# A change to a kernel

A Trainium2 kernel in raw Bass. Each change is traced through the code before it is run; then its result is given, and at the end why.

## The inputs

From the reference program:

~~~python
D_MODEL = 1024
BATCH = 1
SEQ = 512
DEPTH = 2
HEAD_DIM = 64
RET_HEADS = 8
DIL_HEADS = 8
SB_HEADS = D_MODEL // HEAD_DIM
RET_WIDTH = RET_HEADS * HEAD_DIM
DIL_WIDTH = DIL_HEADS * HEAD_DIM
SB_WIDTH = SB_HEADS * HEAD_DIM
HYB_IN = 4 * RET_WIDTH + 3 * DIL_WIDTH
D_FF = 2816
BLOCK = 128
RET_CHUNK = 128
RET_ROPE_THETA = 10000.0
ROPE_THETA = 500000.0
ROPE_DIM = HEAD_DIM // 4
DILATED_PATTERNS = ((128, 1), (512, 4), (2048, 16))
NORM_EPS = 1e-6
GN_EPS = 1e-5
N_EVEN = (DEPTH + 1) // 2
N_ODD = DEPTH // 2
MIX_WIDTH = D_MODEL
POOL_WIDTH = D_MODEL // 2
POOL_WINDOWS = (2, 4, 8, 16)
POOL_GROUPS = len(POOL_WINDOWS)
POOL_GC = POOL_WIDTH // POOL_GROUPS
NSA_HEADS = (MIX_WIDTH - POOL_WIDTH) // HEAD_DIM
KV_GROUPS = 2
HEADS_PER_GROUP = NSA_HEADS // KV_GROUPS
N_BRANCH = 3
CMP_LEN = 32
CMP_STRIDE = 16
SEL_LEN = 64
SEL_TOPN = 16
WINDOW = 512
Q_BLOCK = 128
D_FF_2 = 4 * D_MODEL
ROPE_THETA_2 = 10000.0
EPS = 1e-6
NEG = -1e30
FORCED_SCORE = 1e4
def setup_inputs(seed=0):
    out = dict(first_inputs(seed))
    for name, value in second_inputs(seed + 1).items():
        if name != "x":
            out[name + "_2"] = value
    return out
def setup_inputs(seed=0):
    import zlib
    import numpy as np
    out = dict(_drawn_inputs(seed))
    spreads = {}
    factors = {'ffn1_norm': 3.903,
     'ffn2_norm': 5.185,
     'ret_gn': 6.666,
     'final_norm': 2.67,
     'b_mod_2': 2.736,
     'norm1_2': 6.794,
     'q_norm_2': 8.0,
     'k_norm_2': 8.0}
    for name, (base, spread) in spreads.items():
        noise = np.random.default_rng([zlib.crc32(name.encode()), seed]).standard_normal(out[name].shape)
        drawn = base * np.exp(spread * noise) if base else spread * noise
        out[name] = __import__('jax').numpy.asarray(drawn.astype(out[name].dtype))
    for name, factor in factors.items():
        out[name] = (out[name] * factor).astype(out[name].dtype)
    return out
~~~

## The kernel

This version passes the check below. Parts that the changes do not touch are left out, as marked.

~~~python
from contextlib import ExitStack
import numpy as np
import concourse.bass as bass
from concourse import mybir
ACT = mybir.ActivationFunctionType
ALU = mybir.AluOpType
F32 = mybir.dt.float32
F32R = mybir.dt.float32r
I32 = mybir.dt.int32
X = mybir.AxisListType.X
S = 512
D = 1024
KD = 8
NFF = 22
NFF2 = 32
CUT = 24
NEG = -1e30
UNIT = 2048
NUNIT = 70
# ... lines 20 to 25 stand in the diff
SMALL = 1024
P_FFN1N, P_MIXN, P_FFN2N, P_FINAL = 0, 16, 32, 48
P_N1, P_N2, P_BMOD, P_PSC, P_C, P_PE = 56, 72, 88, 184, 192, 200
P_COLS = 328
class Count:
    def __init__(self, sem):
        self.sem, self.value = sem, 0
class Queued:
    def __init__(self, engine, issue):
        self.engine, self.issue, self.count, self.step = engine, issue, None, 1
    def then_inc(self, count, step=1):
        self.count, self.step = count, step
        count.value += step
        self.engine.newest = (count.sem, count.value)
        return self.engine.newest
    def play(self, e):
        i = self.issue(e)
        if self.count is not None:
            i.then_inc(self.count.sem, self.step)
class Engine:
    def __init__(self):
        self.queue, self.newest = [], None
    def wait(self, *marks):
        for m in marks:
            if isinstance(m, list):
                self.wait(*m)
            elif m is not None:
                self.put(lambda e, m=m: e.wait_ge(*m))
# ... lines 54 to 56 left out
    def dma(self, count, dst, src):
        return self.put(lambda e: e.dma_start(dst, src)).then_inc(count, 16)
    def mm(self, out, lhsT, rhs, start=True, stop=True):
        return self.put(lambda e: e.matmul(out, lhsT, rhs, start=start, stop=stop))
    def three(self, out, ah, al, bh, bl, start=True, stop=True):
        self.mm(out, ah, bh, start=start, stop=False)
        self.mm(out, ah, bl, start=False, stop=False)
        return self.mm(out, al, bh, start=False, stop=stop)
# ... lines 65 to 70 left out
    def tt(self, out, a, b, op):
        return self.put(lambda e: e.tensor_tensor(out, a, b, op))
    def ts(self, out, a, s, op, s2=None, op2=None):
        if op2 is None:
            return self.put(lambda e: e.tensor_scalar(out, a, s, None, op))
        return self.put(lambda e: e.tensor_scalar(out, a, s, s2, op, op2))
    def stt(self, out, a, s, b, op, op2):
        return self.put(lambda e: e.scalar_tensor_tensor(out=out, in0=a, scalar=s, in1=b, op0=op, op1=op2))
# ... lines 79 to 88 left out
    def fill(self, out, v):
        return self.put(lambda e: e.memset(out, v))
# ... lines 91 to 93 left out
class Marks(dict):
    def __missing__(self, key):
        return None
def f(ap):
    return ap.bitcast(F32)
def tokens(j, n=128):
    return slice(128 * j, 128 * j + n)
def half_rows(par):
    return slice(64 * par, 64 * par + 64), slice(64 - 64 * par, 128 - 64 * par)
def run(gen, *others):
    debt, n = [0.0] * len(others), 0
    while True:
# ... lines 106 to 110 left out
        for i, (g, rate, start) in enumerate(others):
            if n > start:
                debt[i] += rate
            while debt[i] >= 1:
                debt[i] -= 1
                next(g, None)
def chain(*gens):
    for g in gens:
        yield from g
def drain(gen):
    for _ in gen:
        pass
def queue_all(nc, ctx, dram, upto):
    pe, act, dve, pool, sp = (Engine() for _ in range(5))
    def sem(name):
        return Count(ctx.enter_context(nc.semaphore(name)))
    s_dense, s_turn, s_score, s_weigh = sem("s_dense"), sem("s_turn"), sem("s_score"), sem("s_weigh")
    s_cmp, s_sums, s_spread = sem("s_cmp"), sem("s_sums"), sem("s_spread")
# ... lines 129 to 135 stand in the diff
    s_heads, s_dve = sem("s_heads"), sem("s_dve")
    s_sum = sem("s_sum")
    s_scaled, s_kept, s_window, s_fill = sem("s_scaled"), sem("s_kept"), sem("s_window"), sem("s_fill")
    s_raw = [sem(f"s_raw{i}") for i in range(NRAW)]
    s_mod = [sem(f"s_mod{i}") for i in range(2)]
    s_in = iter([sem(f"s_in{i}") for i in range(60)])
    s_out = [sem(f"s_out{i}") for i in range(KD)]
    base = (nc.sbuf_base + 31) // 32 * 32
    size = (nc.sbuf_usable_end - base) // 32 * 32 - 64
    ctx.enter_context(nc.sbuf_tensor("arena", [128, size // 4], F32))
    psum = [ctx.enter_context(nc.psum_tensor(f"bank{i}", [128, 512], F32)) for i in range(8)]
    used = 0
    def fix(name, shape, dt=F32):
        nonlocal used
# ... lines 150 to 156 left out
    res = [fix(f"x{m}", [128, 512]) for m in range(KD)]
    ident = fix("ident", [128, 128])
    onesr = fix("ones", [128, 128], F32R)
    ones = f(onesr[:, :])
    par = fix("par", [128, P_COLS])
# ... lines 162 to 166 left out
    h_var, h_rs, h_rt = (fix(n, [128, 32]) for n in ("var", "rs", "rt"))
    rt2 = fix("rt2", [128, 32])
    R = fix("R", [128, 512])
# ... lines 170 to 174 left out
    n_acc, n_sq = [fix("n_acc", [128, 512])], [[fix(f"n_sq{i}", [128, 512]) for i in range(2)]]
    rc, ms, n_tmp = (fix(n, [128, 4]) for n in ("n_rc", "n_ms", "n_tmp"))
    units = base + used
    n_acc.append(at(64, "n2_acc", [128, 512]))
    n_sq.append([at(65 + i, f"n2_sq{i}", [128, 512]) for i in range(2)])
    rc2, ms2, n_tmp2 = (at(67 + i, n, [128, 4]) for i, n in enumerate(("n2_rc", "n2_ms", "n2_tmp")))
# ... lines 181 to 186 left out
    def rsqrt(out, v, tmp, v_ready):
        root = rt2[0:v.shape[0], 0:v.shape[1]]
        dve.wait(v_ready)
        guess = dve.ts(out.bitcast(I32), v.bitcast(I32), -0.5, ALU.mult, float(0x5F3759DF), ALU.add).then_inc(s_dve)
        dve.wait(guess)
        better = dve.tt(root, out, v, ALU.mult).then_inc(s_dve)
        for i in range(3):
            dve.wait(better)
            step = dve.stt(tmp, root, -0.5, out, ALU.mult, ALU.mult).then_inc(s_dve)
            dve.wait(step)
            if i < 2:
# ... lines 198 to 203 stand in the diff
        if i < w_blocks:
            sp.wait(w_low[i - NRAW])
            w_came[i] = sp.dma(s_raw[i % NRAW], w_raw[i % NRAW][:, :], dram["w"][i])
    def split(i):
        if i < w_blocks:
            raw, hi, lo = w_raw[i % NRAW], w_hi[i % NHL], w_lo[i % NHL]
            act.wait(w_came[i], w_done[i - NHL])
            w_high[i] = act.copy_as(hi[:, :], raw[:, :]).then_inc(s_high)
            dve.wait(w_high[i])
            w_low[i] = dve.tt(lo[:, :], raw[:, :], f(hi[:, :]), ALU.subtract).then_inc(s_low)
            fetch(i + NRAW)
    def take(n, splits=True):
        nonlocal w_pos
# ... lines 217 to 227 left out
    def tile_product(out, wh, wl, A, A_ready, k, start, stop, tok=None):
# ... lines 229 to 239 left out
        w_last = pe.mm(out, *low_product, start=False, stop=stop).then_inc(s_dense)
        return w_last
    def gemm_t(b, A, A_ready, ks, free):
        pe.wait(free)
        for i, k in enumerate(ks):
            wh, wl = take(1)
            tile_product(psum[b][:, :], wh, wl, A, A_ready, k, i == 0, i == len(ks) - 1)
            yield
        return w_last
# ... lines 249 to 271 left out
    def gemm_n(A, A_ready, free, each, first=False):
# ... lines 273 to 276 left out
    def tr(b, j, src, n=128):
        rows = src.shape[-1]
        return pe.turn(psum[b][0:rows, n * j:n * j + n], src, ident[0:n, 0:n])
    def parcol(col):
        return par[:, col:col + 1]
    def end():
        return [e.newest for e in (pe, act, dve, pool)]
    def prep(A, A_ready, m, gcol, x_ready, free):
        x, g = res[m][:, :], parcol(gcol + m)
        act.wait(x_ready, free)
        high = act.copy_as(A[m][0][:, :], x, scale=g).then_inc(s_high)
        dve.wait(high)
        low = dve.stt(A[m][1][:, :], x, g, f(A[m][0][:, :]), ALU.mult, ALU.subtract).then_inc(s_low)
        A_ready[m, "high"], A_ready[m] = high, low
        add_square(0, m, x, x_ready)
    R_ready = R_used = spread_done = None
# ... lines 293 to 329 stand in the diff
    def ffn1(place, A, A_ready, after_x, before, banks, mods_done):
        nonlocal R_used
        H, H_ready = place_h[place], Marks()
        tg = [at(60 + i, f"tg{i}_{w_pos}", [128, 512]) for i in range(2)]
        tu = [at(62 + i, f"tu{i}_{w_pos}", [128, 512]) for i in range(2)]
# ... lines 335 to 355 stand in the diff
            if j > 17:
                act.wait(mods_done)
            high[j] = act.copy_as(H[j][0][:, :], u[:, :]).then_inc(s_high)
# ... lines 359 to 364 stand in the diff
            down = yield from gemm_t(4 + m % 2, H, H_ready, range(NFF), added[m - 2])
            added[m] = residual(m, 4 + m % 2, 0.5, down)
            after_x(m, added[m], up)
        return [up_free[NFF - 1], added[7]]
    def modulate(todo, before, done):
        tag = f"{todo[0][0]}{todo[0][1]}"
        raw = [at(52 + 2 * i, f"mod_raw{i}_{tag}", [128, 1024]) for i in range(2)]
        total = at(56, "mod_acc" + tag, [128, 1024])
        h, l = (at(58 + i, f"mod_{'hl'[i]}_{tag}", [128, 512], F32R) for i in range(2))
        junk = at(69, "mod_junk" + tag, [128, 128])
        parts = [(lay, s, k) for lay, s in todo for k in range(KD)]
        came, mac = Marks(), Marks()
        def load(i):
            if i < len(parts):
                lay, s, k = parts[i]
                src = dram["w_mod"][lay, 128 * k:128 * k + 128, 1024 * s:1024 * s + 1024]
                sp.wait(mac[i - 2], before)
                came[i] = sp.dma(s_mod[i % 2], raw[i % 2][:, :], src)
# ... lines 383 to 386 left out
        for lay, s in todo:
            for k in range(KD):
                r, ck = raw[i % 2], cact[:, k:k + 1]
                dve.wait(came[i])
                if k == 0:
                    dve.wait(cact_ready, low)
                    mac[i] = dve.ts(total[:, :], r[:, :], ck, ALU.mult).then_inc(s_mac)
                else:
                    dve.wait(mac[i - 1])
                    mac[i] = dve.stt(total[:, :], r[:, :], ck, total[:, :], ALU.mult, ALU.add).then_inc(s_mac)
# ... lines 397 to 399 left out
            for q in range(2):
# ... lines 401 to 404 left out
                low = dve.tt(l[:, :], part, f(h[:, :]), ALU.subtract).then_inc(s_low)
# ... lines 406 to 409 left out
                product = pe.mm(psum[7][:, :], onesr[:, :], l[:, :], start=False).then_inc(s_spread)
                yield
                for e in range(4):
                    col = 48 * lay + 8 * s + 4 * q + e
                    dve.wait(product, column)
                    column = dve.ttr(junk[:, :], psum[7][:, tokens(e)], ident[:, :], 1.0, 0.0, ALU.mult,
                                     ALU.add, mod[:, col:col + 1]).then_inc(s_column)
# ... lines 417 to 419 left out
            ready = dve.tt(m, m, par[:, P_BMOD + cols:P_BMOD + cols + 8], ALU.add).then_inc(s_rot)
            if s in (1, 4):
# ... lines 422 to 424 left out
                plus = dve.ts(g, m, 1.0, ALU.add).then_inc(s_dve)
                dve.wait(plus)
                ready = dve.tt(g, g, par[:, n:n + 8], ALU.mult).then_inc(s_rot)
# ... lines 428 to 430 left out
    def stack(src, src_ready, j, b, free, q, k2, before):
        bank = psum[b]
        n = 64 * q.shape[1]
        pe.wait(src_ready, free)
        for p in range(n // 128):
            turned = tr(b, p, src[:, tokens(p)]).then_inc(s_turn)
# ... lines 437 to 440 left out
        for par in range(2):
            own, other = half_rows(par)
            high = act.copy_as(q[own, par::2, tok], bt[own]).then_inc(s_high)
            if k2 is not None:
                high = act.copy_as(k2[other, par::2, tok], bt[own]).then_inc(s_high)
        yield
        dve.wait(high, before)
        for par in range(2):
            own, other = half_rows(par)
            low = dve.tt(q[other, par::2, tok], bt[own], f(q[own, par::2, tok]), ALU.subtract).then_inc(s_low)
            if k2 is not None:
                low = dve.tt(k2[own, par::2, tok], bt[own], f(q[own, par::2, tok]), ALU.subtract).then_inc(s_low)
        yield
        return turned, low
    def stacks(tok, tok_ready, free, q, k2, turned, stacked, before, ahead=None):
# ... lines 456 to 461 left out
    def rotate(s, C, Sn, tmp, *ready):
# ... lines 463 to 472 left out
        return dve.tt(s, s, m.rearrange("p (h w) -> p h w", h=nh), ALU.add).then_inc(s_dve)
    def values(j, product, vh, vl, cols, rc, before):
        src = psum[j][:, cols]
        act.wait(product, before)
        if rc is None:
            high = act.copy_as(vh[:, j, :], src).then_inc(s_high)
            dve.wait(high)
            return dve.tt(vl[:, j, :], src, f(vh[:, j, :]), ALU.subtract).then_inc(s_low)
        r = rc[:, j:j + 1]
        high = act.copy_as(vh[:, j, :], src, scale=r).then_inc(s_high)
        dve.wait(high)
        return dve.stt(vl[:, j, :], src, r, f(vh[:, j, :]), ALU.mult, ALU.subtract).then_inc(s_low)
    def head_out(B, B_ready, k, h, b, product, before):
        src = psum[b][0:64, :]
        rows, _ = half_rows(h % 2)
        act.wait(product, before)
        high = act.copy_as(B[k][0][rows, :], src).then_inc(s_high)
        dve.wait(high, before)
        low = dve.tt(B[k][1][rows, :], src, f(B[k][0][rows, :]), ALU.subtract).then_inc(s_low)
# ... lines 492 to 501 left out
    def softmax(items, table, P, PT, banks, before):
        n = len(items)
        score, masked, prob, scaled, turned, high, low, weighed = (Marks() for _ in range(8))
        masked[-2], masked[-1], low[-2], low[-1] = (banks[b] for b in (2, 3, 4, 5))
        out_free = {6: banks[6], 7: banks[7]}
        def scores(i):
# ... lines 508 to 510 left out
            score[i] = pe.mm(psum[b][:, 0:it["n"]], it["q"], it["k2"], start=False).then_inc(s_score)
# ... lines 512 to 555 left out
    def retention(Q, K1, K2, V, qk_ready, v_ready, tri, d, done, before):
# ... lines 557 to 561 left out
        score, causal, high, low, weighed, turned, out, centred, var_ready = (Marks() for _ in range(9))
        averaged, squared = Marks(), Marks()
# ... lines 564 to 591 left out
        def copy_out(i):
            h, k = items[i]
            if k == 3:
                rows, _ = half_rows(h % 2)
# ... lines 596 to 603 left out
        def average(i):
            p, m = i // 8, h_mean[i // 8 % 2]
            if i % 8 == 7:
                dve.wait(turned[p], centred[p - 2])
                total = dve.reduce(m[:, 0:8], heads(psum[6][:, :]), ALU.add).then_inc(s_dve)
# ... lines 609 to 633 left out
    def hybrid(A, A_ready, B, B_ready, after_x, before, banks):
# ... lines 635 to 674 left out
        def scale_decay():
            if not rr_ready:
                dve.wait(rc_ready, rr_came, rope_r_came)
                for which in range(2):
                    for j in range(4):
                        t = dve.ts(rr[:, which, j, :], rr[:, which, j, :], rc[:, j:j + 1], ALU.mult).then_inc(s_dve)
# ... lines 681 to 684 left out
        for _ in range(16):
            next(g)
        rc_ready = stats([banks[1], R_ready])
        run(g)
        bg = rotated_stacks(64, rope_r, q_free, [banks[1], rc_ready], Q, None, q_turned, q_ready, before)
        run(gemm_n(A, A_ready, q_free, scaled(1, q_turned, k_free)), (bg, 1, 3))
        drain(bg)
        bg = rotated_stacks(64, rope_r, k_free, q_ready, K1, K2, k_turned, k_ready, before)
# ... lines 693 to 695 left out
        drain(bg)
# ... lines 697 to 701 left out
        gate = at(60, "ret_gate", [128, 4, 4, 128])
        gate_ready, gate_free = Marks(), Marks()
        def silu(j, product):
            act.wait(product, rc_ready, before)
            gate_free[j] = act.copy_as(gate[:, :, j, :], psum[j][:, :].rearrange("p (a e) -> p a e", a=4), ACT.Silu,
                                       scale=rc[:, j:j + 1]).then_inc(s_copy)
        run(gemm_n(A, A_ready, v_ready, silu), (ret, 1, 6))
        def scale_gate():
            dve.wait(gn_came)
            for j in range(4):
                dve.wait(gate_free[j])
# ... lines 713 to 721 left out
        bg = rotated_stacks(16, rope_d, dq_free, ret_done, Qd, None, q_turned, q_ready, ret_done)
        run(gemm_n(A, A_ready, dq_free, scaled_dil(q_turned, dk_free)), (bg, 1, 3))
        drain(bg)
        bg = rotated_stacks(16, rope_d, dk_free, q_ready, K1d, K2d, k_turned, k_ready, ret_done)
        B = [(at(56 + p, f"ret_out{p}h", [128, 512], F32R), at(60 + p, f"ret_out{p}l", [128, 512], F32R))
             for p in range(4)] + B[4:]
        def retained():
            dve.wait(ret_done)
            var = dve.ts(h_rs[:, :], h_var[:, :], 1.0 / 64, ALU.mult, 1e-5, ALU.add).then_inc(s_dve)
            rstd = rsqrt(h_var[:, :], h_rs[:, :], h_rt[:, :], var)
            low, gated = rstd, Marks()
            def gate_pair(p):
# ... lines 734 to 739 left out
                gated[p] = dve.tt(d[p][:, :], d[p][:, :], g, ALU.mult).then_inc(s_dve)
            gate_pair(0)
            yield
            for p in range(4):
# ... lines 744 to 746 left out
                pe.wait(gated[p], low)
                for j in range(4):
                    turned = tr(7, j, d[p][:, tokens(j)]).then_inc(s_turn)
# ... lines 750 to 754 left out
                low = dve.tt(B[p][1][:, :], psum[7][:, :], f(B[p][0][:, :]), ALU.subtract).then_inc(s_low)
# ... lines 756 to 764 left out
        drain(bg)
# ... lines 766 to 785 left out
        for _ in range(6):
            next(dense)
        banks = {2: v_ready[2], 3: v_ready[3], 4: k_ready, 5: k_ready, 6: k_ready, 7: B_ready[3]}
        before = [ret_done, k_turned[3], dil_table_came]
# ... lines 790 to 797 left out
    def stick(A, A_ready, B, B_ready, after_x, before, banks):
        over, strict = at(63, "sb_over", [128, 512]), small("sb_strict", 0, [128, 128])
        pool.wait(before)
        over_came = pool.dma(next(s_in), over[:, :], dram["sb_over"])
        strict_came = pool.dma(next(s_in), strict[:, :], dram["sb_strict"])
# ... lines 803 to 809 left out
        P = [at(53 + i, f"sb_p{i}", [128, 512]) for i in range(4)]
        PT = [(at(57 + 2 * i, f"sb_pt{i}h", [128, 512], F32R), at(58 + 2 * i, f"sb_pt{i}l", [128, 512], F32R))
              for i in range(3)]
        edge = [pool.fill(b[:, 511:512], 1.0).then_inc(s_fill) for b in N]
        items = []
        product, free, v_ready, k_split, vt_turned, parts = Marks(), Marks(), Marks(), Marks(), Marks(), []
        free[-2] = free[-1] = banks[0]
        score, stay, take, kept, scanned, times, turned, high, low, weighed = (Marks() for _ in range(10))
# ... lines 818 to 831 stand in the diff
            def q_low(par):
                dve.wait(high[par], score[last])
                free[bq] = dve.tt(Q[other[par], par, :], psum[bq % 2][own[par], :], f(Q[own[par], par, :]),
                                  ALU.subtract).then_inc(s_low)
            def k_copy():
                dve.wait(product[bk], R_ready, k_split[p - 1], before)
                free[bk] = dve.tt(kt[:, :], psum[bk % 2][:, :], R[:, :], ALU.mult).then_inc(s_qkv)
            def k_high(par):
                act.wait(free[bk], score[last])
                act.copy_as(K1[own[par], par, :], kt[own[par], :])
                high[par] = act.copy_as(K2[other[par], par, :], kt[own[par], :]).then_inc(s_high)
            def k_low(par):
                dve.wait(high[par], score[last])
                dve.tt(K1[other[par], par, :], kt[own[par], :], f(K1[own[par], par, :]), ALU.subtract)
                k_split[p] = dve.tt(K2[own[par], par, :], kt[own[par], :], f(K1[own[par], par, :]),
                                    ALU.subtract).then_inc(s_low)
            def v_copy():
                nonlocal R_used
                dve.wait(product[bv], vt_turned[p - 1])
                R_used = dve.tt(vt[:, :], psum[bv % 2][:, :], R[:, :], ALU.mult).then_inc(s_qkv)
            def v_turn():
                pe.wait(R_used)
                for j in range(4):
                    vt_turned[p] = tr(bv % 2, j, vt[:, tokens(j)]).then_inc(s_turn)
            rows = lambda v: v[:, :, :].rearrange("p a b -> p (a b)")
            def v_high():
                act.wait(vt_turned[p], weighed[last], before)
                high[0] = act.copy_as(rows(vh), psum[bv % 2][:, :]).then_inc(s_high)
            def v_low():
                dve.wait(high[0], weighed[last])
# ... lines 862 to 873 stand in the diff
            yield from product_and_parts(bv)
            parts.extend([[v_copy], [], [v_turn], [v_high], [v_low]])
            for hh in range(2):
                for j in range(4):
                    items.append(dict(p=p, hh=hh, j=j, n=128 * j + 128, out=6 + hh, v=(vh, vl),
                                      vc=slice(64 * hh, 64 * hh + 64), first=True, last=True))
        def product_and_parts(n):
            for _ in gemm_t(n % 2, A, A_ready, range(KD), free[n - 2]):
# ... lines 882 to 884 left out
        def next_part():
            if parts:
                part = parts.pop(0)
                if part:
                    part[0](*part[1:])
        def scores(i):
# ... lines 891 to 895 left out
            score[i] = pe.mm(psum[b][:, 0:n], q, pr["K2"][:, hh, 0:n], start=False).then_inc(s_score)
        def sig(i):
            n, j, b = items[i]["n"], items[i]["j"], 2 + i % 2
            act.wait(score[i], times[i - 3], edge, rs_ready)
            stay[i] = act.copy_as(N[i % 3][:, 512 - n:511], psum[b][:, 1:n], ACT.Sigmoid,
                                  scale=h_rs[:, 4 + j:5 + j]).then_inc(s_sig)
            act.wait(turned[i - 4])
            take[i] = act.copy_as(P[i % 4][:, 0:n], psum[b][:, 0:n], ACT.Sigmoid, scale=h_rs[:, j:j + 1]).then_inc(s_sig)
# ... lines 904 to 914 left out
        def turn(i):
            pe.wait(times[i], low[i - 2])
            for k in range(items[i]["n"] // 128):
                turned[i] = tr(4 + i % 2, k, P[i % 4][:, tokens(k)]).then_inc(s_turn)
# ... lines 919 to 922 left out
        def part_low(i):
            n, (h, l) = items[i]["n"], PT[i % 3]
            dve.wait(high[i])
            low[i] = dve.tt(l[:, 0:n], psum[4 + i % 2][:, 0:n], f(h[:, 0:n]), ALU.subtract).then_inc(s_low)
# ... lines 927 to 968 left out
    def operand2(A, A_ready, lay, which, before):
# ... lines 970 to 972 left out
        for m in range(KD):
            g = g2[:, 16 * lay + 8 * which + m:16 * lay + 8 * which + m + 1]
            shift, s = modcol(lay, 3 * which, m), tmp[m % 3]
            dve.wait(R_ready, low[m - 3], before)
            normed = dve.stt(s[:, :], res[m][:, :], g, R[:, :], ALU.mult, ALU.mult).then_inc(s_dve)
# ... lines 978 to 980 left out
            low[m] = dve.stt(A[m][1][:, :], s[:, :], shift, f(A[m][0][:, :]), ALU.add, ALU.subtract).then_inc(s_low)
            A_ready[m, "high"], A_ready[m] = high, low[m]
            R_used = normed
            yield
    def ahead(gen):
        for _ in range(AHEAD):
            next(gen)
        return gen
    def mixer2(A, A_ready, B, B_ready, lay, after_x, operand, late, before, banks):
# ... lines 990 to 1004 left out
        T = [at(57 + i, f"rope_g{i}{tag}", [128, 2, 4, 64]) for i in range(3)]
        Q = at(32, "nsa_q" + tag, [128, 8, 512], F32R)
# ... lines 1007 to 1021 left out
        def rms_rotate(tok, n, taken, turns, ready, tmp_free):
            summed, last = Marks(), folded
            for j in range(4):
                s = n_sq[0][j % 2][:, 0:64 * n]
                act.wait(taken[j], summed[j - 2], spread_done)
                squared = act.copy_as(s, tok[j][:, 0:64 * n], ACT.Square).then_inc(s_square)
# ... lines 1028 to 1031 left out
            mean = dve.ts(ss[:, 0:4 * n], ss[:, 0:4 * n], 1.0 / 64, ALU.mult, 1e-6, ALU.add).then_inc(s_dve)
# ... lines 1033 to 1062 left out
        bg = normed_stacks(tokk, 4, k_taken, [(slice(0, 128), T[1]), (slice(128, 256), T[2])], k_rot, before,
# ... lines 1064 to 1118 left out
        def centre(n, src, dst, step, t):
# ... lines 1120 to 1123 left out
            mean = dve.stt(dst[:, 16:512], src[:, 16:512], 1.0 / step, u[:, 16:512], ALU.mult,
# ... lines 1125 to 1217 left out
        def keys_and_gates():
# ... lines 1219 to 1265 left out
            for i in range(4):
                rows = slice(32 * i, 32 * i + 32)
                x = psum[2][rows, 64:192].rearrange("p (g e) -> p g e", g=2)
                cv_ready = dve.tt(Vl[rows, :, i, :], x, f(Vh[rows, :, i, :]), ALU.subtract).then_inc(s_low)
# ... lines 1270 to 1281 left out
        def cmp_mask(j):
            s, m = s3(j), h_mean[j % 2]
            dve.wait(score[j], cmask_came, sc_turned[j - 3], q_turned[3])
            s_free[j] = dve.tt(s, psum[6 + j % 2][:, 0:256].rearrange("p (h n) -> p h n", n=32),
                               cmask[:, j, :].unsqueeze(1).to_broadcast([128, 8, 32]), ALU.add).then_inc(s_mask)
# ... lines 1287 to 1292 left out
        def cmp_share(j):
            s, m = s3(j), h_mean[j % 2]
            dve.wait(prob[j])
            t = dve.reduce(m[:, 0:8], s, ALU.add).then_inc(s_dve)
# ... lines 1297 to 1302 left out
        def cmp_turn(j):
            pe.wait(shared[j], t_free[j - 2])
            for g in range(2):
                sc_turned[j] = tr(4 + j % 2, g, sc[j % 3][:, tokens(g)]).then_inc(s_turn)
            x = psum[4 + j % 2][:, 0:256].rearrange("p (g t) -> p g t", g=2)
            act.wait(sc_turned[j])
            t_high[j] = act.copy_as(pch[:, :, tokens(j)], x).then_inc(s_high)
        def cmp_low(j):
            x = psum[4 + j % 2][:, 0:256].rearrange("p (g t) -> p g t", g=2)
            dve.wait(t_high[j])
            pc_ready[j] = t_free[j] = dve.tt(pcl[:, :, tokens(j)], x, f(pch[:, :, tokens(j)]),
                                             ALU.subtract).then_inc(s_low)
# ... lines 1315 to 1323 left out
        bg = chain(keys_and_gates(), compressed())
# ... lines 1325 to 1329 left out
        def add_compressed(g, h, o, j):
            pe.wait(cv_ready, pc_ready[j])
            return pe.three(psum[o][0:64, tokens(j)], Vh[:, g, h % 4, :], Vl[:, g, h % 4, :], pch[:, g, tokens(j)],
                            pcl[:, g, tokens(j)], False, True).then_inc(s_weigh)
# ... lines 1334 to 1364 left out
        before = [a_free, table_came]
        free = {2: cv_ready, 3: u_ready[3], 4: pc_ready[3], 5: pc_ready[3], 6: s_free[3], 7: s_free[3]}
# ... lines 1367 to 1373 left out
    def ffn2(A, A_ready, lay, after_x, before, banks):
        places = place_h[16]
        u = [at(64 + i, f"relu{i}_{lay}", [128, 512]) for i in range(4)]
        high, low, relu, n = Marks(), Marks(), Marks(), 0
        h_free = before
        def squared_relu(b, i, product):
# ... lines 1380 to 1388 left out
            low[n] = dve.tt(H[i][1][:, :], y[:, :], f(H[i][0][:, :]), ALU.subtract).then_inc(s_low)
# ... lines 1390 to 1392 left out
        for start, count in ((0, CUT), (CUT, NFF2 - CUT)):
            H, H_ready = places[0:count], Marks()
            j = 0
            if start == 0:
                yield from gemm_quad(A, A_ready, [banks[0], banks[1], banks[1], banks[1]],
                                     lambda i, product: squared_relu(i, i, product))
                j = 4
            for j in range(j, count):
                product = yield from gemm_t(j % 4, A, A_ready, range(KD), relu[j % 4])
                squared_relu(j % 4, j, product)
            for m in range(KD):
                product = yield from gemm_t(4 + m % 2, H, H_ready, range(count), added[m - 2])
                added[m] = residual(m, 4 + m % 2, modcol(lay, 5, m), product)
                if start:
                    after_x(m, added[m], w_last)
            added[-2], added[-1] = added[6], added[7]
            h_free = product
        return [relu[3], added[7]]
    def store(m, x_ready):
        sp.wait(x_ready)
        return sp.dma(s_out[m], dram["out"][m], res[m][:, :])
# ... lines 1414 to 1437 stand in the diff
        return lambda m, x_ready, free: prep(B, B_ready, m, gcol, x_ready, free)
    def finish(m, x_ready, free):
        x = res[m][:, :]
        squared = add_square(0, m, x, x_ready)
        dve.wait(squared)
        t = dve.ts(x, x, parcol(P_FINAL + m), ALU.mult).then_inc(s_dve)
        add_square(1, m, x, t)
    def square(m, x_ready, free):
        add_square(0, m, res[m][:, :], x_ready)
    for lay in range(2):
        done, B, B_ready = [], (a0, a16)[lay], Marks()
        mods = modulate([(lay, s) for s in range(3)], before, done)
        banks = run(ffn1(16 * lay, A, A_ready, to(B, B_ready, P_MIXN + 8 * lay), before, banks, done),
                    (mods, 0.16, 0))
        before = end()
# ... lines 1453 to 1455 left out
        A, A_ready = a16, Marks()
        banks = run(mixer(B, B_ready, a0, Marks(), to(A, A_ready, P_FFN2N + 8 * lay), before, banks))
        before = end()
        if upto == f"b{lay}":
            return result()
        done, B, B_ready = [], a16, Marks()
        mods = modulate([(lay, s) for s in range(3, 6)], before, done)
        after = finish if lay else to(B, B_ready, P_FFN1N + 8)
# ... lines 1464 to 1479 stand in the diff
        rc_ready = rsqrt(rc[:, :], ms[:, :], n_tmp[:, :], t)
        diag = diagonals(rc, rc_ready)
        yield
        yield
        spread(diag)
        yield
        pool.wait(R_ready)
        for m in range(KD):
            R_used = pool.tt(res[m][:, :], res[m][:, :], R[:, :], ALU.mult).then_inc(s_scaled)
    if upto == "d":
        drain(operand)
        drain(normalise())
        return result()
    for lay in range(2):
        before = end()
        late = chain() if lay else normalise()
        banks = run(mixer2(A, A_ready, a0, Marks(), lay, square, operand, late, before, banks))
# ... lines 1497 to 1504 stand in the diff
            break
        banks = run(ffn2(A, A_ready, lay, square, before, banks), (operand, OPR, 0))
# ... lines 1507 to 1514 stand in the diff
    run(ffn2(A, A_ready, 1, lambda m, x_ready, free: stored.append(store(m, x_ready)), before, banks),
        (operand, OPR, 0))
    return result(stored)
def program(nc, dram, upto=None):
    with ExitStack() as ctx:
        pe, act, dve, pool, sp, stored = queue_all(nc, ctx, dram, upto)
        block = ctx.enter_context(nc.Block())
        @block.tensor
        def _(e):
            pe.play(e)
        @block.scalar
        def _(e):
            act.play(e)
        @block.vector
        def _(e):
            dve.play(e)
        @block.gpsimd
        def _(e):
            pool.play(e)
        @block.sync
        def _(e):
            sp.play(e)
            for sem, value in stored:
                e.wait_ge(sem, value)
# ... lines 1539 to 1544 left out
def pack_weights(i):
# ... lines 1546 to 1566 left out
    for l in range(2):
# ... lines 1568 to 1587 left out
        t1, t2 = tiles_t(i["w_ff1_2"][l]), tiles_t(i["w_ff2_2"][l])
# ... lines 1589 to 1600 left out
def tables():
# ... lines 1602 to 1610 left out
    up, down = np.exp(t[:, None] * g), np.exp(-t[:, None] * g) / 8
# ... lines 1612 to 1632 left out
def pack(i):
# ... lines 1634 to 1645 left out
    par = [col(i["ffn1_norm"][l]) for l in range(2)]
# ... lines 1647 to 1658 left out
def kernel(**inputs):
# ... lines 1660 to 1663 left out
    dram = {k: nc.dram_tensor("in_" + k, v.shape, mybir.dt.from_np(v.dtype), kind="ExternalInput").ap()
            for k, v in arrays.items()}
    dram["out"] = nc.dram_tensor("out", (8, 128, 512), F32, kind="ExternalOutput").ap()
# ... lines 1667 to 1669 left out
~~~

## The check

Each version is built for the chip and then run in the instruction-level simulator with its race detector on. The run must end, and the outputs must be finite and agree with the reference within bounds. A version can fail by a data race, a semaphore race, a deadlock, NaN or inf, wrong values, a read of memory that it has not written, or a refusal by the build. The simulator fills memory that was never written with NaN and refuses most reads of bytes that still belong to an earlier tile. The race detector takes semaphore waits and drains, with what follows from them, as order. Queue order serves between TensorE's matmuls and transposes, except in the row-tile case below; on another engine it does not order a compute instruction's write after an earlier compute instruction's read, whatever the distance. It also counts as data races, when nothing orders them, two engines on one PSUM bank and 32-partition quadrant, reads included; two matmuls from different row tiles of one tiling mode into one bank and quadrant; and two Pool instructions in which different Q7 cores both read or both write the same 16 partitions, the cores being counted from each operand's start partition. A wait on an engine's compute instruction covers its earlier compute instructions. Most reads of SBUF or PSUM bytes last written under another tensor's name are refused, padding included.

## Change 1, to the kernel above

~~~diff
--- before.py
+++ after.py
@@ -20,6 +20,11 @@
 NRAW = 3
 NHL = 3
 HALF = 4
+CK0 = 0
+CKW = 0
+CK1 = 8
+CK2 = 10
+CK3 = 10
 AHEAD = 2
 OPR = 0.25
 LATE = 25
@@ -129,7 +134,7 @@
     s_high, s_square, s_silu = sem("s_high"), sem("s_square"), sem("s_silu")
     s_exp, s_sig, s_row, s_relu = sem("s_exp"), sem("s_sig"), sem("s_row"), sem("s_relu")
     s_cact, s_copy = sem("s_cact"), sem("s_copy")
-    s_low, s_sum7, s_res, s_gate = sem("s_low"), sem("s_sum7"), sem("s_res"), sem("s_gate")
+    s_low, s_res, s_gate = sem("s_low"), sem("s_res"), sem("s_gate")
     s_up, s_gate_up, s_mac, s_column = sem("s_up"), sem("s_gate_up"), sem("s_mac"), sem("s_column")
     s_rot, s_mask, s_centre, s_var = sem("s_rot"), sem("s_mask"), sem("s_centre"), sem("s_var")
     s_qkv, s_scan, s_times, s_taps = sem("s_qkv"), sem("s_scan"), sem("s_times"), sem("s_taps")
@@ -198,6 +203,10 @@
                 dve.stt(root, tmp, 1.5, root, ALU.add, ALU.mult)
             better = dve.stt(out, tmp, 1.5, out, ALU.add, ALU.mult).then_inc(s_dve)
         return better
+    def keep_clock(n, b=7):
+        many = onesr[:, :].unsqueeze(1).to_broadcast([128, 4, 128])
+        for _ in range(n):
+            pe.mm(psum[b][:, :].rearrange("p (a c) -> p a c", a=4), onesr[:, :], many)
     w_blocks, w_pos, w_last = dram["w"].shape[0], 0, None
     w_came, w_high, w_low, w_done = Marks(), Marks(), Marks(), Marks()
     def fetch(i):
@@ -293,37 +302,48 @@
     def diagonals(rc, rc_ready):
         dve.wait(rc_ready, spread_done)
         return [dve.ts(n_sq[0][1][:, tokens(j)], ident[:, :], rc[:, j:j + 1], ALU.mult).then_inc(s_dve) for j in range(4)]
-    def spread(diag):
+    def spread(diag, idle=False):
         nonlocal R_ready, spread_done
-        pe.wait(R_ready)
+        pe.wait(R_ready, ident_came)
+        if idle:
+            keep_clock(CK2)
         for j in range(4):
             pe.wait(diag[j])
             spread_done = pe.mm(psum[6][:, tokens(j)], ones, n_sq[0][1][:, tokens(j)]).then_inc(s_spread)
+        if idle:
+            keep_clock(CK3)
         act.wait(spread_done, R_used)
         R_ready = act.copy_as(R[:, :], psum[6][:, :]).then_inc(s_row)
-    summed, counted = [Marks(), Marks()], [None, None]
+    summed, counted = [Marks(), Marks()], [Marks(), Marks()]
     def add_square(n, m, x, x_ready):
         a, s = n_acc[n], n_sq[n][m % 2]
         if m == 0:
-            act.wait(x_ready, counted[n])
+            act.wait(x_ready, counted[n][6])
             squared = summed[n][0] = act.copy_as(a[:, :], x, ACT.Square).then_inc(s_square)
         else:
-            act.wait(x_ready, summed[n][m - 2] if m > 1 else spread_done)
+            act.wait(x_ready, summed[n][m - 2] if m > 1 else [spread_done, counted[n][7]])
             squared = act.copy_as(s[:, :], x, ACT.Square).then_inc(s_square)
-            e, sums = (pool, s_sum) if m < 7 else (dve, s_sum7)
-            e.wait(squared, summed[n][m - 1])
-            summed[n][m] = e.tt(a[:, :], a[:, :], s[:, :], ALU.add).then_inc(sums)
+            if m == 7:
+                summed[n][m] = squared
+            else:
+                pool.wait(squared, summed[n][m - 1])
+                summed[n][m] = pool.tt(a[:, :], a[:, :], s[:, :], ALU.add).then_inc(s_sum)
         return squared
-    def count(n, free):
-        pe.wait(summed[n][7], free)
-        for j in range(4):
-            counted[n] = pe.mm(psum[6 + n][:, j:j + 1], n_acc[n][:, tokens(j)], ones[:, 0:1]).then_inc(s_sums)
+    def count(n, free, idle=False):
+        for m, b, squares in ((6, 6 + n, n_acc[n]), (7, 4 + n, n_sq[n][1])):
+            if idle and m == 7:
+                keep_clock(CK1)
+            pe.wait(summed[n][m], free)
+            for j in range(4):
+                counted[n][m] = pe.mm(psum[b][:, j:j + 1], squares[:, tokens(j)], ones[:, 0:1]).then_inc(s_sums)
         return counted[n]
-    def stats(free):
-        total = count(0, free)
-        dve.wait(total)
-        mean = dve.ts(ms[:, :], psum[6][:, 0:4], 1.0 / D, ALU.mult, 1e-6, ALU.add).then_inc(s_dve)
-        return rsqrt(rc[:, :], ms[:, :], n_tmp[:, :], mean)
+    def mean(ms, n, eps, total):
+        dve.wait(total[6])
+        t = dve.ts(ms[:, :], psum[6 + n][:, 0:4], 1.0 / D, ALU.mult, eps, ALU.add).then_inc(s_dve)
+        dve.wait(total[7], t)
+        return dve.stt(ms[:, :], psum[4 + n][:, 0:4], 1.0 / D, ms[:, :], ALU.mult, ALU.add).then_inc(s_dve)
+    def stats(free, idle=False):
+        return rsqrt(rc[:, :], ms[:, :], n_tmp[:, :], mean(ms, 0, 1e-6, count(0, free, idle)))
     def residual(m, b, scale, product):
         dve.wait(product)
         return dve.stt(res[m][:, :], psum[b][:, :], scale, res[m][:, :], ALU.mult, ALU.add).then_inc(s_res)
@@ -335,21 +355,14 @@
         gate_free, up_free, product, high, low = (Marks() for _ in range(5))
         gate_free[-2], up_free[-2] = banks
         gate_free[-1] = up_free[-1] = banks[1]
-        for j in range(NFF):
-            bg, bu = 2 * (j % 2), 2 * (j % 2) + 1
-            gate = yield from gemm_t(bg, A, A_ready, range(KD), gate_free[j - 2])
-            if j == 0:
-                rc_ready = stats([banks[1], R_ready])
-            up = yield from gemm_t(bu, A, A_ready, range(KD), up_free[j - 2])
-            if j == 0:
-                spread(diagonals(rc, rc_ready))
+        def gated(j, gate, up):
             g, u = tg[j % 2], tu[j % 2]
             dve.wait(gate, R_ready, product[j - 2], before)
-            gate_free[j] = dve.tt(g[:, :], psum[bg][:, :], R[:, :], ALU.mult).then_inc(s_gate)
+            gate_free[j] = dve.tt(g[:, :], psum[2 * (j % 2)][:, :], R[:, :], ALU.mult).then_inc(s_gate)
             act.wait(gate_free[j])
             silu = act.copy_as(g[:, :], g[:, :], ACT.Silu).then_inc(s_silu)
             dve.wait(up, high[j - 2], low[j - 2])
-            up_free[j] = dve.tt(u[:, :], psum[bu][:, :], R[:, :], ALU.mult).then_inc(s_up)
+            up_free[j] = dve.tt(u[:, :], psum[2 * (j % 2) + 1][:, :], R[:, :], ALU.mult).then_inc(s_up)
             dve.wait(silu, up_free[j])
             product[j] = dve.tt(u[:, :], u[:, :], g[:, :], ALU.mult).then_inc(s_gate_up)
             act.wait(product[j], before)
@@ -359,6 +372,19 @@
             dve.wait(high[j])
             low[j] = dve.tt(H[j][1][:, :], u[:, :], f(H[j][0][:, :]), ALU.subtract).then_inc(s_low)
             H_ready[j] = low[j]
+        first = None
+        for j in range(NFF):
+            gate = yield from gemm_t(2 * (j % 2), A, A_ready, range(KD), gate_free[j - 2])
+            if j == 0:
+                rc_ready = stats([banks[1], R_ready])
+            if j == 1:
+                spread(diagonals(rc, rc_ready))
+                gated(0, *first)
+            up = yield from gemm_t(2 * (j % 2) + 1, A, A_ready, range(KD), up_free[j - 2])
+            if j == 0:
+                first = gate, up
+            else:
+                gated(j, gate, up)
         R_used = up_free[NFF - 1]
         added = Marks({-2: banks[1], -1: banks[1]})
         for m in range(KD):
@@ -818,14 +844,22 @@
         out_free = {6: banks[1], 7: banks[1]}
         for i in (-2, -1):
             take[i] = low[i] = banks[1]
-        rs_ready = None
+        rs_ready = diag = None
         def project(p):
-            nonlocal rs_ready, R_used
+            nonlocal R_used
             pr, last = pairs[p % 2], 8 * (p - 1) - 1
             Q, K1, K2, vh, vl = (pr[n] for n in ("Q", "K1", "K2", "vh", "vl"))
             bq, bk, bv = (3 * p + i for i in range(3))
             own, other = zip(half_rows(0), half_rows(1))
             high = Marks()
+            def scales():
+                nonlocal rs_ready, diag
+                rc_ready = stats([banks[1], R_ready])
+                diag = diagonals(rc, rc_ready)
+                dve.wait(rc_ready)
+                t = dve.ts(h_rs[:, 0:4], rc[:, :], 0.125, ALU.mult).then_inc(s_dve)
+                dve.wait(t)
+                rs_ready = dve.ts(h_rs[:, 4:8], rc[:, :], -0.125, ALU.mult).then_inc(s_dve)
             def q_high(par):
                 act.wait(product[bq], score[last], before)
                 high[par] = act.copy_as(Q[own[par], par, :], psum[bq % 2][own[par], :]).then_inc(s_high)
@@ -862,12 +896,7 @@
                 v_ready[p] = free[bv] = dve.tt(rows(vl), psum[bv % 2][:, :], f(rows(vh)), ALU.subtract).then_inc(s_low)
             yield from product_and_parts(bq)
             if p == 0:
-                rc_ready = stats([banks[1], R_ready])
-                spread(diagonals(rc, rc_ready))
-                dve.wait(rc_ready)
-                t = dve.ts(h_rs[:, 0:4], rc[:, :], 0.125, ALU.mult).then_inc(s_dve)
-                dve.wait(t)
-                rs_ready = dve.ts(h_rs[:, 4:8], rc[:, :], -0.125, ALU.mult).then_inc(s_dve)
+                parts.extend([[scales], [], [], [lambda: spread(diag)]])
             parts.extend([[q_high, 0], [q_high, 1], [q_low, 0], [q_low, 1]])
             yield from product_and_parts(bk)
             parts.extend([[k_copy], [k_high, 0], [k_high, 1], [k_low, 0], [k_low, 1]])
@@ -1414,24 +1443,34 @@
     def result(stored=None):
         return pe, act, dve, pool, sp, stored or [store(m, end()) for m in range(KD)]
     a0, a16 = place_a[0], place_a[16]
-    x_came = [sp.dma(next(s_in), res[0][:, :], dram["x"][0])]
-    par_came = act.dma(next(s_in), par[:, :], dram["par"])
+    ones_ready = pool.fill(ones, 1.0).then_inc(s_fill)
+    x_came = Marks()
+    def load_x(e, m):
+        x_came[m] = e.dma(next(s_in), res[m][:, :], dram["x"][m])
+    par_came = pool.dma(next(s_in), par[:, :], dram["par"])
+    load_x(sp, 0)
     fetch(0)
-    for m in range(1, KD):
-        x_came.append((act if m % 2 else sp).dma(next(s_in), res[m][:, :], dram["x"][m]))
-    ident_came = act.dma(next(s_in), ident[:, :], dram["ident"])
-    ones_ready = pool.fill(ones, 1.0).then_inc(s_fill)
+    load_x(sp, 1)
+    load_x(pool, 2)
+    load_x(sp, 3)
+    fetch(1)
+    load_x(pool, 4)
+    load_x(sp, 5)
+    load_x(pool, 6)
+    load_x(sp, 7)
+    ident_came = pool.dma(next(s_in), ident[:, :], dram["ident"])
+    fetch(2)
     A, A_ready = a0, Marks()
     act.wait(par_came)
     for m in range(KD):
         if m == 1:
-            fetch(1)
             split(0)
-            fetch(2)
+        if m == 6:
             split(1)
         prep(A, A_ready, m, P_FFN1N, x_came[m], None)
     cact_ready = act.copy_as(cact[:, :], par[:, P_C:P_C + KD], ACT.Silu).then_inc(s_cact)
-    pe.wait(ones_ready, ident_came)
+    pe.wait(ones_ready, A_ready.get((0, "high")) if CKW else None)
+    keep_clock(CK0)
     dve.wait(ident_came)
     before, banks = None, [None, None]
     def to(B, B_ready, gcol):
@@ -1464,16 +1503,13 @@
         banks = run(ffn1(16, A, A_ready, after, before, banks, done), (mods, 0.16, 0))
         A, A_ready = B, B_ready
         before = end()
-    count(0, R_ready)
-    total = count(1, before)
-    dve.wait(total)
-    t = dve.ts(ms[:, :], psum[6][:, 0:4], 1.0 / D, ALU.mult, 1e-6, ALU.add).then_inc(s_dve)
-    dve.wait(t)
-    t2 = dve.ts(ms2[:, :], psum[7][:, 0:4], 1.0 / D, ALU.mult).then_inc(s_dve)
+    sums = count(0, R_ready), count(1, before, True)
+    t = mean(ms, 0, 1e-6, sums[0])
+    t2 = mean(ms2, 1, 0.0, sums[1])
     dve.wait(t2)
     t2 = dve.stt(ms2[:, :], ms[:, :], 1e-6, ms2[:, :], ALU.mult, ALU.add).then_inc(s_dve)
     both = rsqrt(rc2[:, :], ms2[:, :], n_tmp2[:, :], t2)
-    spread(diagonals(rc2, both))
+    spread(diagonals(rc2, both), True)
     operand = ahead(operand2(A, A_ready, 0, 0, before))
     def normalise():
         nonlocal R_used
@@ -1497,8 +1533,7 @@
         before = end()
         if upto == f"e{lay}":
             return result()
-        rc_ready = stats([before, R_ready])
-        spread(diagonals(rc, rc_ready))
+        spread(diagonals(rc, stats([before, R_ready], True)), True)
         A_ready = Marks()
         operand = ahead(operand2(A, A_ready, lay, 1, before))
         if lay == 1:
@@ -1507,8 +1542,7 @@
         if upto == "f0":
             return result()
         before = end()
-        rc_ready = stats([R_ready])
-        spread(diagonals(rc, rc_ready))
+        spread(diagonals(rc, stats([R_ready], True)), True)
         A_ready = Marks()
         operand = ahead(operand2(A, A_ready, 1, 0, before))
     stored = []
~~~

### Trace

1. Hunks in order.
- Constants: CK0=CKW=0, CK1=8, CK2=CK3=10.
- Semaphore `s_sum7` removed.
- New `keep_clock(n, b=7)`: PE matmuls over all 512 columns of bank 7.
- `spread` gains `idle`, with dummies before and after the bank 6 matmuls.
- `add_square`: square 7 stays in `n_sq[n][1]` and is no longer added.
- `count`: sums of 0..6 go to bank 6+n, square 7 goes to bank 4+n, and there are dummies between when idle.
- New `mean`; `stats` uses it.
- `ffn1`: `gated` is factored out, and spread and gated(0) move behind gate 1.
- `stick`: scales and spread become parts.
- Start-up: loads move between queues, and `split(1)` comes later.
- After the first half: `count(1, before, True)`, two means, `spread(..., True)`. The later statistics are also idle.

2. Who still uses `s_sum7`? The only printed user was the old `add_square`, now removed. Its consumer `summed[n][7]` is now the ACT mark `squared`. Closed.

3. `keep_clock` operands: lhsT is [128,128] of `onesr`, the moving operand is [128,4,128] with a step-0 middle dim (512 columns), and the output is psum[b] viewed as 4×128, one 2 KiB bank in fp32. Partitions come from dim 0. The bytes of `onesr` are filled by `pool.fill(ones, 1.0)`, and PE does `pe.wait(ones_ready, ...)` before any matmul. Legal and written. With CK0=0 the start-up call emits nothing.

4. `add_square`, n=0. m=0: `act.wait(x_ready, counted[n][6])` protects n_acc, which the m=6 count reads. m=1 writes n_sq[0][1] and waits `[spread_done, counted[n][7]]`, covering both the count of square 7 and the diagonals' readers. m=7 writes slot 1 and waits summed[5], Pool's last read of slot 1. `diagonals` then overwrites n_sq[0][1]: it waits `rc_ready`, which follows `dve.wait(total[7], t)`, hence after the count matmuls read it. Ordered.

5. Bank 4 is a new target of `count(0)`. Is its last reader done? In `ffn1`, layer 0, banks are None and the bank is fresh. In the mixers, `free` holds banks[1]=added[7], and the DVE mark covers added[6]. For the plain `count(0, R_ready)` at the half, free lacks it, but the m=7 matmuls wait `summed[0][7]`, an ACT square that waited `x_ready`=added[7]. That covers bank 4's reader added[6]. The next PE write of bank 4 in `ffn1` (down, m=0) uses H, whose lows are DVE instructions after `mean`. Closed by H_ready.

6. `ffn1` reorder. j=0: gate to bank 0, stats, up to bank 1, `first` saved. j=1: gate to bank 2 (free banks[1]), spread, gated(0), up to bank 3, gated(1). j=2: gate waits gate_free[0], already recorded. j=21: gated(21) before `R_used = up_free[21]`. PE's spread waits only for diag, on DVE, whose predecessors need no later PE work: weight splits queued ahead wait on earlier w_done marks. No cycle. Bank 6, read by ACT into R, was freed through R_ready.

7. `stick`: the parts are scales, two empties, spread, q_high and so on. `k_copy` is appended after product bk begins. `next_part` is visible, but the lines calling it are left out (882 to 884). The four added parts precede q_high in the same list, and pop(0) keeps that order, so `k_copy` is built after spread and its R_ready is the new one. `diag` is nonlocal in scales and read when the lambda runs. Bank 4's next PE writer, `turn`, waits `times`, which needs later DVE results. Closed.

8. Start-up: fetches 0, 1, 2 are each issued once, and split(0) issues fetch 3 after w_low[0]. Each x load takes its own semaphore from `s_in`. `ident` is no longer awaited by PE at the start, but `spread` waits `ident_came` before any later transpose. DVE waits it too. Fine.

9. Idle count with n=1. The tuple is `((6, 6 + n, n_acc[n]), (7, 4 + n, n_sq[n][1]))`, giving (6, bank 7) and (7, bank 5). PE order from `count(1, before, True)`:
- wait summed[1][6] and before;
- four matmuls to psum[7][:, 0..3], incrementing s_sums (mark total[6]);
- `keep_clock(CK1)` with default b=7: eight matmuls over psum[7][:, 0:512], start=True, no semaphore;
- wait summed[1][7], four matmuls to bank 5 (total[7]).

Does DVE read bank 7 before or after the dummies? `mean(ms2, 1, 0.0, ...)` does `dve.wait(total[6])`, then reads `psum[6 + n][:, 0:4]`, which is psum[7]. total[6] belongs to a matmul ahead of the dummies, so nothing places the read after them. PE has no wait on DVE between, since `pe.wait(summed[n][m], free)` for m=7 comes after the dummies and names ACT's square and old marks. So the DVE read and eight full-bank PE writes are unordered, on all four quadrants of one bank.

10. Could another wait order the pair? DVE's two n=0 mean instructions precede it and wait on s_sums marks of count(0), earlier still. `total[7]` is waited only after the read. `spread(..., True)` then runs `pe.wait(R_ready, ident_came)`, with R_ready an older ACT mark, and ten more dummies into bank 7 before `pe.wait(diag[j])`. Those are unordered against the same read too. The PSUM page of the Trainium skill says a TensorE write and a VectorE read on one bank and quadrant collide, with no arbitration. A late read would also yield 128 from ones·ones instead of the sum.

11. The other idle calls have n=0: sums sit in banks 6 and 4, and bank 7 holds nothing live. The e-point has `before`. At the f-point bank 7 was last used by mixer2, whose marks were in the e-point's free. No fault is needed there.

12. Weighing: the start, both ffn1 phases and the mixers trace clean. The first fault met is at the half-way statistics, where `keep_clock` writes bank 7 while its sums still await the DVE read. The missing order exists on every schedule. Wrong second-norm statistics would be the secondary effect. Forecast: the race detector reports a PSUM data race on bank 7 between PE and DVE.

Verdict before the run: it fails with a data race (chance of passing: 3 in 100).

### Result

The version failed with a data race.

~~~text
PsumBankConflict: PSUM bank conflict (core 0): DVE READ(bank7) and the earlier PE WRITE(bank7) both use PSUM bank 7, partitions 0-31, and nothing orders them: the earlier instruction is PE instruction #9550 and engine DVE is only synchronized with PE instructions through #9536.
Prior Instruction I-17492 :  PE Matmult out=[dt.float32@bank7_set:[[512, 128], [1, 512]]] in=[dt.float32r@ones_58_set:[[128, 128], [0, 4], [1, 128]], dt.float32r@ones_58_set:[[128, 128], [1, 128]]] start_tensor_calc=True stop_tensor_calc=True tile_size=(128, 128) tile_position=(0, 0) 
Current Instruction I-41267 : DVE TensorScalarPtr wait:S[s_sums]>=60 out=[dt.float32@n2_ms_95_set:[[4, 128], [1, 4]]] in=[dt.float32@bank7_set:[[512, 128], [1, 4]], 0.0009765625, 0] op0=AluOpType.mult reverse0=False op1=AluOpType.add reverse1=False apply_transpose=False is_tensor_scalar_addr=False is_scalar_tensor_tensor=False is_tensor_tensor_scan=False negate_second_output=False  update:S[s_dve]++1
~~~

## Trying a fix

Steps 9 and 10 found it. `s_sums>=60` is `total[6]` of `count(1, before, True)`: six statistics give 48, `count(0)` 8, its first four matmuls 4. PE #9550 is a later `keep_clock` dummy, 14 past #9536. The halfway sums need a bank the dummies avoid.

~~~diff
--- before.py
+++ after.py
@@ -331,5 +331,5 @@
         return squared
     def count(n, free, idle=False):
-        for m, b, squares in ((6, 6 + n, n_acc[n]), (7, 4 + n, n_sq[n][1])):
+        for m, b, squares in ((6, 6 - 3 * n, n_acc[n]), (7, 4 + n, n_sq[n][1])):
             if idle and m == 7:
                 keep_clock(CK1)
@@ -340,5 +340,5 @@
     def mean(ms, n, eps, total):
         dve.wait(total[6])
-        t = dve.ts(ms[:, :], psum[6 + n][:, 0:4], 1.0 / D, ALU.mult, eps, ALU.add).then_inc(s_dve)
+        t = dve.ts(ms[:, :], psum[6 - 3 * n][:, 0:4], 1.0 / D, ALU.mult, eps, ALU.add).then_inc(s_dve)
         dve.wait(total[7], t)
         return dve.stt(ms[:, :], psum[4 + n][:, 0:4], 1.0 / D, ms[:, :], ALU.mult, ALU.add).then_inc(s_dve)
~~~

For n=1 the sums move to bank 3; n=0 keeps bank 6. `before` frees banks 3, 5 and 7 ahead of the first matmul. No dummy touches bank 3, and its next PE write follows `pe.wait(diag[j])`, hence DVE's read. Both CK1 and CK2 dummies then meet no live sums. No semaphore count or space changes. The remaining risk is a second fault after this point, in the left-out lines of `mixer2` or `ffn2`. Chance of passing: 85 in 100.

The patched version passed the check.

The run bears out the cause: with the halfway sums in bank 3, the race on bank 7 is gone and no second fault shows; the patched version was not run on a chip. The patch cures the fault. It adds no wait and keeps every dummy, giving up only bank 3 for those sums. Both lines had to move together, since `mean` must read where `count` writes. No further printed place needs mending.

## Why change 1 failed

The rule comes from the check's text: two engines on one PSUM bank and quadrant need an order, and a mark raised before the filler gives none. Before the change no filler existed, and the next PE work in `spread` waited for `diag`, hence for DVE's reads. A chip would likely be harmed (not run): the PSUM page says such a TensorE write and VectorE read raise `PSUM_COLLISION`, and the reader mostly gets wrong data.

The trace in hindsight. Step 9 decided it, pairing the eight dummies on bank 7 with the read behind `total[6]`; step 10 rightly ruled out other waits and added the ten dummies of `spread`. Its value of 128 recounts: 128 products of one. Two side remarks are false, and neither touches the forecast. Step 11 says that at the f-point bank 7 "was last used by mixer2", but the idle `stats` and `spread` of the e-point have written their own dummies there since; these are PE writes too, so queue order serves. Step 6 says that PE's spread "waits only for diag", but `spread` also has `pe.wait(R_ready, ident_came)`, an older ACT mark and a load, so no cycle follows. The mixer closures behind step 12's "trace clean" rest partly on left-out lines; step 7 admits that lines 882 to 884 are unseen. The patched version keeps the split sums, the moved `spread`, the start-up loads and all the dummies, and it passes, so the simulator accepts those together.

To carry over. When filler matmuls are added to keep TensorE busy, list every other engine that still has to read or write the PSUM bank they write, and check that PE waits for that access, or give the filler a bank that no other engine still has to access; a semaphore raised before the filler does not order it.
